# A change to a kernel

A Trainium2 kernel in raw Bass for eight cores. Each change is traced through the code before it is run; then its result is given, and at the end why.

## The inputs

From the reference program:

~~~python
D_MODEL = 1024
BATCH = 1
SEQ = 1024
DEPTH = 1
CHUNK = 64
EPS = 1e-6
SSM_HEADS = 16
SSM_HEAD_DIM = 64
SSM_WIDTH = SSM_HEADS * SSM_HEAD_DIM
SSM_GROUPS = 2
D_STATE = 128
SSM_CONV = 4
XBC_WIDTH = SSM_WIDTH + 2 * SSM_GROUPS * D_STATE
ATTN_HEADS = 16
KV_HEADS = 4
HEAD_DIM = 64
ATTN_WIDTH = ATTN_HEADS * HEAD_DIM
KV_WIDTH = KV_HEADS * HEAD_DIM
WINDOW = 128
WINDOW_CHUNKS = WINDOW // CHUNK
ROPE_DIMS = HEAD_DIM // 4
ROPE_THETA = 500000.0
MIX_WIDTH = SSM_WIDTH + ATTN_WIDTH
IN_WIDTH = SSM_WIDTH + XBC_WIDTH + SSM_HEADS + ATTN_WIDTH + 2 * KV_WIDTH
D_FF = 2816
FFN_CONV = 3
kernel_name = 'hymba_ssd_swa_sink_convglu_block'
_drawn_inputs = setup_inputs
def setup_inputs(seed: int = 0) -> dict:
    key = jax.random.key(seed)
    ks = jax.random.split(key, 20)
    f32 = jnp.float32
    x = jax.random.normal(ks[0], (BATCH, SEQ, D_MODEL), f32)
    offset = jax.random.randint(ks[1], (BATCH, 1), 0, 1024) * CHUNK
    positions = (offset + jnp.arange(SEQ)[None, :]).astype(jnp.int32)
    norm_mix = 1.0 + 0.02 * jax.random.normal(ks[2], (DEPTH, D_MODEL), f32)
    w_in = jax.random.normal(ks[3], (DEPTH, D_MODEL, IN_WIDTH), f32) * D_MODEL ** -0.5
    conv_w = jax.random.normal(ks[4], (DEPTH, SSM_CONV, XBC_WIDTH), f32) * SSM_CONV ** -0.5
    conv_b = 0.02 * jax.random.normal(ks[5], (DEPTH, XBC_WIDTH), f32)
    dt0 = jnp.exp(jax.random.uniform(ks[6], (DEPTH, SSM_HEADS), f32, np.log(1e-3), np.log(1e-1)))
    dt_bias = dt0 + jnp.log(-jnp.expm1(-dt0))
    a_log = jnp.log(jax.random.uniform(ks[7], (DEPTH, SSM_HEADS), f32, 1.0, 16.0))
    d_skip = 1.0 + 0.1 * jax.random.normal(ks[8], (DEPTH, SSM_HEADS), f32)
    ssm_norm = 1.0 + 0.02 * jax.random.normal(ks[9], (DEPTH, SSM_WIDTH), f32)
    q_norm = 1.0 + 0.02 * jax.random.normal(ks[10], (DEPTH, HEAD_DIM), f32)
    k_norm = 1.0 + 0.02 * jax.random.normal(ks[11], (DEPTH, HEAD_DIM), f32)
    sinks = 0.5 * jax.random.normal(ks[12], (DEPTH, ATTN_HEADS), f32)
    w_out = jax.random.normal(ks[13], (DEPTH, MIX_WIDTH, D_MODEL), f32) * MIX_WIDTH ** -0.5
    norm_ffn = 1.0 + 0.02 * jax.random.normal(ks[14], (DEPTH, D_MODEL), f32)
    w_ffn_in = jax.random.normal(ks[15], (DEPTH, D_MODEL, 2 * D_FF), f32) * D_MODEL ** -0.5
    ffn_conv_w = jax.random.normal(ks[16], (DEPTH, FFN_CONV, D_FF), f32) * FFN_CONV ** -0.5
    ffn_conv_b = 0.02 * jax.random.normal(ks[17], (DEPTH, D_FF), f32)
    w_ffn_out = jax.random.normal(ks[18], (DEPTH, D_FF, D_MODEL), f32) * D_FF ** -0.5
    return {'x': x, 'positions': positions, 'norm_mix': norm_mix, 'w_in': w_in,
            'conv_w': conv_w, 'conv_b': conv_b, 'dt_bias': dt_bias, 'a_log': a_log,
            'd_skip': d_skip, 'ssm_norm': ssm_norm, 'q_norm': q_norm, 'k_norm': k_norm,
            'sinks': sinks, 'w_out': w_out, 'norm_ffn': norm_ffn, 'w_ffn_in': w_ffn_in,
            'ffn_conv_w': ffn_conv_w, 'ffn_conv_b': ffn_conv_b, 'w_ffn_out': w_ffn_out}
def setup_inputs(seed=0):
    import zlib
    import numpy as np
    out = dict(_drawn_inputs(seed))
    spreads = {}
    factors = {'norm_mix': 2.829,
     'conv_b': 2.997,
     'ssm_norm': 4.523,
     'q_norm': 8.0,
     'k_norm': 8.0,
     'sinks': 8.0,
     'norm_ffn': 4.507,
     'ffn_conv_b': 6.382,
     'd_skip': 40.526}
    for name, (base, spread) in spreads.items():
        noise = np.random.default_rng([zlib.crc32(name.encode()), seed]).standard_normal(out[name].shape)
        drawn = base * np.exp(spread * noise) if base else spread * noise
        out[name] = __import__('jax').numpy.asarray(drawn.astype(out[name].dtype))
    for name, factor in factors.items():
        out[name] = (out[name] * factor).astype(out[name].dtype)
    return out
~~~

## The kernel

This version passes the check below. Parts that the changes do not touch are left out, as marked.

~~~python
from contextlib import ExitStack
import numpy as np
import concourse.bass as bass
from concourse import mybir
F32 = mybir.dt.float32
F32R = mybir.dt.float32r
I32 = mybir.dt.int32
ACT = mybir.ActivationFunctionType
ALU = mybir.AluOpType
AX = mybir.AxisListType
NCORES = 8
P = 128
L = 1024
D = 1024
NK = D // P
NT = L // P
EPS = 1e-6
PASSES = ("hi", 0), ("hi", 1), ("lo", 0)
SSM_H, SSM_P, SSM_G, STATE, SSM_CONV = 16, 64, 2, 128, 4
# ... lines 20 to 22 left out
ROPE = HD // 4
RH = ROPE // 2
# ... lines 25 to 29 left out
D_FF = 2816
NF = D_FF // P
FFN_CONV = 3
BIG = 1e30
OWN = L // NCORES
HALO = FFN_CONV - 1
NE = OWN + HALO
E0 = L - NE
KEY0 = L - 2 * P
NKEY = L - KEY0
QPAD = 8
NQ, QC0 = OWN + QPAD, L - OWN - QPAD
CC0 = E0 - 4
NC_ = L - CC0
NCH = 256
NCHUNK = L // NCH
PRE_T = KEY0 // P
# ... lines 47 to 59 stand in the diff
BLOCKS = [("B", g) for g in range(SSM_G)] + [("x", j) for j in range(NK)]
UNITS = WINDOWS + BLOCKS + [("attn", m) for m in range(NK)] + [("ssm", m) for m in range(NK)] + FFN_ORDER
# ... lines 62 to 68 stand in the diff
                  ("ffn_b", NF), ("gq", 1), ("gq_pair", 1), ("gk", 1), ("gk_pair", 1), ("dskip", NK), ("valid", NT), ("inv_freq", 1),
                  ("sink", 8), ("sink_halo", 1), ("dt_bias", SSM_H), ("a_log", SSM_H), ("key_mask", CHUNK)):
    VEC[_name] = slice(_n, _n + _w)
    _n += _w
NVEC = _n
CST, _n = {}, 0
for _name, _w in (("ident", P), ("ones", P), ("upto", P), ("after", P), ("pair", P), ("half", 2), ("cap6", NE), ("cap7", NE)):
    CST[_name] = slice(_n, _n + _w)
    _n += _w
NCST = _n
def slot(u):
    return u % EARLY_SLOTS if u < U_OUT else (u - U_OUT) % SLOTS
SLOT_COUNT = [sum(slot(v) == slot(u) for v in range(u + 1)) for u in range(NU)]
BEFORE = [max((v for v in range(u) if slot(v) == slot(u)), default=SPLIT[NB - 1] if u >= U_OUT else None) for u in range(NU)]
USED = [sum(v not in SPLIT for v in range(u + 1)) for u in range(NU)]
class Chain:
    def __init__(self, eng, sem):
        self.eng, self.sem, self.n = eng, sem, 0
    def link(self, ins, meanwhile=lambda: None):
        ins.then_inc(self.sem, 1)
        self.n += 1
        meanwhile()
        self.eng.wait_ge(self.sem, self.n)
# ... lines 92 to 95 left out
def share(nc, ctx, *groups):
    size = lambda group: sum(-(-int(np.prod(shape[1:])) // 8) * 8 for _, shape, _ in group)
    most, out = max(size(g) for g in groups), {}
    for n, group in enumerate(groups):
        last = n == len(groups) - 1
        with ExitStack() as brief:
            stack = ctx if last else brief
            for name, shape, dt in group:
                out[name] = stack.enter_context(nc.sbuf_tensor(name, shape, dt))
            if last and size(group) < most:
                ctx.enter_context(nc.sbuf_tensor(f"rest_of_{group[0][0]}", [P, most - size(group)], F32))
    return out
def build():
# ... lines 109 to 116 left out
    w_d = dram_in("w", [NU, P, D])
    out_d = nc.dram_tensor("out", [OWN, D], F32, kind="ExternalOutput").ap()
    ctx = ExitStack()
    sb = lambda name, shape, dt=F32: ctx.enter_context(nc.sbuf_tensor(name, shape, dt))
    sem = lambda name: ctx.enter_context(nc.semaphore(name))
# ... lines 122 to 129 stand in the diff
    qT, kT, vt, xn = (own[n] for n in ("qT", "kT", "vt", "x_ext_sb"))
    rs_e = [own[f"rs_e{i}"] for i in range(2)]
    xd = [sb(f"xd{n}", [P, NE]) for n in range(2)]
    CT = sb("CT", [P, SSM_G, NE])
    zy = sb("zy", [P, 2, NK, NE])
    zr, yv = zy[:, 0], zy[:, 1]
    flat3 = lambda ap: ap[:, :, :, :].rearrange("p a b c -> p (a b c)")
    token_rs = sb("token_rs", [P, 1])
    eps, power = sb("eps", [P, 1]), sb("power", [P, 17])
    k_ms, k_rs, q_ms, q_rs = sb("k_ms", [P, 8]), sb("k_rs", [P, 8]), sb("q_ms", [P, 17]), sb("q_rs", [P, 17])
    nsink = sb("nsink", [P, 9])
    top, ntop, sink_arg, sink_exp, row_sum, inv = (sb(n, [P, 17]) for n in ("top", "ntop", "sink_arg", "sink_exp", "row_sum", "inv"))
    t1, t2, t3, t4 = (sb(f"dt_{n}", [P, NT, SSM_H]) for n in range(4))
    dt, dA, wx, ea = sb("dt_sb", [P, NT, SSM_H]), sb("dA", [P, NT, SSM_H]), sb("wx", [P, NT, SSM_H]), sb("ea", [P, SSM_H])
    nacs = sb("nacs", [P, 2, SSM_H])
    scan_size = 2 * NT * P + 2 * 4 * NE + 2 * 2 * NE
    late = share(nc, ctx, [("x_sb", [P, NCHUNK, NK, NCH], F32)],
# ... lines 147 to 154 left out
    xall, W, Ce, prob = ([late[f"{n}{i}"] for i in range(2)] for n in ("xall", "W", "Ce", "prob"))
    three = share(nc, ctx,
                  [("pre", [P, SSM_CONV - 1 + L], F32), ("conv", [P, 2, L], F32), ("bt", [P, PRE_T, SSM_G, STATE], F32),
                   ("cb", [P, SSM_G, 2, NE], F32), ("S", [P, SSM_W], F32), ("acsD0", [SSM_H, 2, NE], F32), ("acsD1", [SSM_H, 2, NE], F32),
# ... lines 159 to 168 stand in the diff
    x_sq = [sq.rearrange("p (k t) -> p k t", k=NK) for sq in (flat3(zy)[:, 0:NK * NCH], three["conv"][:, :, :].rearrange("p a b -> p (a b)"))]
    k_wave, q_wave = turns, rest[:, :, 0:NQ]
    first = share(nc, ctx, [("hT", [P, NK, 2, KEY0], F32R)], [(f"raw{s}", [P, D], F32) for s in range(EARLY_SLOTS, SLOTS)])
    end = share(nc, ctx, [("hT_end", [P, NK, 2, NKEY], F32R)], [("mixS", [P, NK, NE], F32), ("xnT", [P, D], F32)])
    hT, hT_end, mixS, xnT = first["hT"], end["hT_end"], end["mixS"], end["xnT"]
    raw = raw + [first[f"raw{s}"] for s in range(EARLY_SLOTS, SLOTS)]
    psum = lambda name, banks: ctx.enter_context(nc.psum_tensor(name, [P, banks, 512], F32))
    pa, pt, pu = psum("ps_proj", 4), psum("ps_turn", 2), psum("ps_attn", 2)
    ident, ones, upto, after, pair, half = (cst[:, CST[n]] for n in ("ident", "ones", "upto", "after", "pair", "half"))
    caps = [cst[:, CST["cap6"]], cst[:, CST["cap7"]]]
    one = lambda name, n=0: vec[:, VEC[name].start + n:VEC[name].start + n + 1]
    tap = lambda b, j: one("conv_w", b * SSM_CONV + j)
# ... lines 181 to 184 left out
    h_chunk = lambda i, part, ks: hT[:, ks, part, chunk_cols(i)] if i else hT_end[:, ks, part, :]
    h_full = x_sb[:, chunk(0)]
    k_half = [slice(0, NK // 2), slice(NK // 2, NK)]
    x_sums = [pu[:, i % 2, 0:NCH] for i in range(NCHUNK)]
    e_sums = pt[:, 0, 0:NE]
    rs_ps = pt[:, 1, 2 * P:3 * P]
    tiles = flat(pt[:, :, :]).rearrange("p (t c) -> p t c", c=P)
    marks = flat(pa[:, 2:, :]).rearrange("p (n c) -> p n c", c=P)
    heads_out = pa[:, 2, :]
    v_tiles = flat(pu[:, :, :]).rearrange("p (n c) -> p n c", c=P)
    k_sums_ps = pu[:, 1, NCH:NCH + 8]
    q_sums_ps = pu[:, 0, 8 * QPAD:8 * QPAD + 17]
    pair_bank = lambda p: pa[:, p % 4, :]
    decay_ps = pu[:, 1, 0:2 * NE]
# ... lines 199 to 206 left out
    pair_ps = [pu[:, 0, 0:8 * QPAD], pa[:, 2, :], pa[:, 3, :]]
    prob_of = [prob[1][:, 0:1, :], prob[0][:, :, :], prob[1][:, :, :]]
    marks_of = [marks[:, 0:1, :], marks, marks]
    vec_in, cst_in, pos_in, wdt_in, xe_in, out_stored = (sem(n) for n in ("vec_in", "cst_in", "pos_in", "wdt_in", "xe_in", "out_stored"))
    x_in = [sem(f"x_in{n}") for n in range(NCHUNK + 1)]
    raw_in = [sem(f"raw_in{n}") for n in range(SLOTS)]
    w_hi_done, w_lo_done, used, split_used, taken = (sem(n) for n in ("w_hi_done", "w_lo_done", "used", "split_used", "taken"))
    eps_set, x_squared, x_scaled, x_halved, x_summed, rms_done, rs_done, h_hi, h_lo = (
        sem(n) for n in ("eps_set", "x_squared", "x_scaled", "x_halved", "x_summed", "rms_done", "rs_done", "h_hi", "h_lo"))
    vector_step, pool_step = sem("vector_step"), sem("pool_step")
    angles, waved = sem("angles"), sem("waved")
    k_sq, k_perm, k_ss, k_ms_done, k_widened, k_rs_turned, k_cos, k_done = (
        sem(n) for n in ("k_sq", "k_perm", "k_ss", "k_ms_done", "k_widened", "k_rs_turned", "k_cos", "k_done"))
    q_sq, q_perm, q_ss, q_ms_done, q_rs_done, q_cos, q_done = (
        sem(n) for n in ("q_sq", "q_perm", "q_ss", "q_ms_done", "q_rs_done", "q_cos", "q_done"))
    v_turned, v_done, c_conv, c_silu = (sem(n) for n in ("v_turned", "v_done", "c_conv", "c_silu"))
    dtw_hi, dtw_lo, dt_mm, dt_copied, dt_turned, dt_abs, dt_exp, dt_one, dt_ln, dA_ready, sums, r_exp, acs_done = (
        sem(n) for n in ("dtw_hi", "dtw_lo", "dt_mm", "dt_copied", "dt_turned", "dt_abs", "dt_exp", "dt_one", "dt_ln", "dA_ready",
                         "sums", "r_exp", "acs_done"))
    s_mm, ntop_done, exp_done, prob_done, prob_turned, probT_done, pv_mm, aT_done = (
        sem(n) for n in ("s_mm", "ntop_done", "exp_done", "prob_done", "prob_turned", "probT_done", "pv_mm", "aT_done"))
    half_done, pre_done, conv_begun, conv_done, silu, turned_x, tile_read, cb_mm, st_mm, st_copied = (
        sem(n) for n in ("half_done", "pre_done", "conv_begun", "conv_done", "silu", "turned_x", "tile_read", "cb_mm", "st_mm", "st_copied"))
    spread_done, decay_mm, seg_done, w_exp, c_exp, W_done, Ce_done, xd_done, y_mm, y_done = (
        sem(n) for n in ("spread_done", "decay_mm", "seg_done", "w_exp", "c_exp", "W_done", "Ce_done", "xd_done", "y_mm", "y_done"))
    z_silu, gated, y_sq, e_added, e_summed, e_rms, e_rs_done, mixS_done = (
        sem(n) for n in ("z_silu", "gated", "y_sq", "e_added", "e_summed", "e_rms", "e_rs_done", "mixS_done"))
# ... lines 234 to 239 stand in the diff
        eng.wait_ge(used, USED[u])
    def wait_raw(eng, u):
        eng.wait_ge(raw_in[slot(u)], 16 * SLOT_COUNT[u])
    def x_dead(eng):
        eng.wait_ge(h_lo, 2 * NCHUNK)
        eng.wait_ge(x_squared, 2 * NCHUNK)
    with ctx, nc.Block() as block:
        @block.sync
        def _(sp):
            def unit(u):
                if BEFORE[u] in SPLIT and slot(u) >= EARLY_SLOTS and u < U_OUT + SLOTS:
                    sp.wait_ge(split_used, NB)
                elif BEFORE[u] in SPLIT:
                    sp.wait_ge(w_lo_done, SPLIT.index(BEFORE[u]) + 1)
                elif BEFORE[u] is not None:
                    wait_used(sp, BEFORE[u])
                sp.dma_start(raw[slot(u)][:, :], w_d[u]).then_inc(raw_in[slot(u)], 16)
# ... lines 257 to 275 left out
            for u in range(EARLY_SLOTS, NU):
# ... lines 277 to 279 left out
                sp.wait_ge((o_left, o_right)[n], 1)
                sp.dma_start(out_d[:, cols], o[:, cols]).then_inc(out_stored, 16)
            sp.wait_ge(out_stored, 32)
        @block.scalar
# ... lines 284 to 292 stand in the diff
                for h in range(2):
                    act.wait_ge(x_in[i + 1 if i else h], 16)
                    nc.scalar.activation(x_sq[i % 2][:, k_half[h]], x_sb[:, chunk(i), k_half[h]], ACT.Square).then_inc(x_squared, 1)
            def h_high(i):
                for h in range(2):
                    act.wait_ge(x_scaled, 2 * i + h + 1)
                    nc.scalar.activation(h_chunk(i, 0, k_half[h]), x_sb[:, chunk(i), k_half[h]], ACT.Copy).then_inc(h_hi, 1)
            def root(dst, sums_):
                return nc.scalar.activation(dst, sums_, ACT.Sqrt, bias=eps[:, :], scale=1.0 / D)
# ... lines 302 to 306 left out
            def gained(dst, src, gain, k, sem_):
                nc.scalar.activation(dst[:, k, :], src[:, k, :], ACT.Copy, scale=one(gain, k)).then_inc(sem_, 1)
            def token_root(n):
                act.wait_ge(e_summed, n + 1)
                root(rs_e[n][:, :], e_sums).then_inc(e_rms, 1)
            def exps(a):
                cs = stat_cols[a]
                act.wait_ge(ntop_done, a + 1)
                for n in range(cs.stop - cs.start):
                    c = slice(cs.start + n, cs.start + n + 1)
                    nc.scalar.activation(prob_of[a][:, n, :], marks_of[a][:, n, :], ACT.Exp, bias=ntop[:, c], scale=q_rs[:, c], accum_out=row_sum[:, c])
                nc.scalar.activation(sink_exp[:, cs], sink_arg[:, cs], ACT.Exp).then_inc(exp_done, 1)
            def copy_probT(a):
                act.wait_ge(prob_turned, a + 1)
                n = 1 if a == 0 else 8
                nc.scalar.activation(probT[:, 0:n, :], marks[:, 0:n, :], ACT.Copy).then_inc(probT_done, 1)
            def conv_begin(b):
# ... lines 324 to 330 left out
                nc.scalar.activation(conv[b % 2][:, :], pre[:, SSM_CONV - 1:], ACT.Identity, bias=one("conv_b", b),
                                     scale=tap(b, SSM_CONV - 1)).then_inc(conv_begun, 1)
# ... lines 333 to 343 left out
            def copy_cb(g):
                act.wait_ge(cb_mm, g + 1)
                nc.scalar.activation(cb[:, g], two(pt[:, 0, 0:2 * NE], NE), ACT.Copy).then_inc(st_copied, 1)
            def copy_state(j):
                act.wait_ge(st_mm, j + 1)
                nc.scalar.activation(S[:, j * P:(j + 1) * P], pt[:, 0, 0:STATE], ACT.Copy).then_inc(st_copied, 1)
            def conv_gate(f):
                act.wait_ge(gate_read, f + 1)
                if f >= 2:
                    act.wait_ge(hidf_done, f - 1)
                nc.scalar.activation(cv[f % 2][:, :], gate_sb[f % 2][:, HALO:], ACT.Identity, bias=one("ffn_b", f),
                                     scale=one("ffn_w", f * FFN_CONV + 2)).then_inc(cv_begun, 1)
            def silu_gate(f):
                act.wait_ge(cv_done, f + 1)
                nc.scalar.activation(cv[f % 2][:, :], cv[f % 2][:, :], ACT.Silu).then_inc(cv_silu, 1)
# ... lines 359 to 366 stand in the diff
            square_x(0)
            square_x(1)
            h_high(1)
            x_root(0)
# ... lines 371 to 378 left out
            nc.scalar.activation(wdt[:, :, 0, :], wdt_raw[:, :, :], ACT.Copy).then_inc(dtw_hi, 1)
# ... lines 380 to 383 left out
            split_hi(0)
            split_hi(1)
            for b in range(2 + NK):
# ... lines 387 to 395 left out
                if b == 1:
                    nc.scalar.activation(ea[:, :], vec[:, VEC["a_log"]], ACT.Exp)
                    act.wait_ge(dt_abs, 1)
                    nc.scalar.activation(t2[:, :, :], t2[:, :, :], ACT.Exp, scale=-1.0).then_inc(dt_exp, 1)
# ... lines 400 to 402 left out
                    nc.scalar.activation(vt[:, :, :], flat(pu[:, :, :])[:, 0:3 * KV_H * HD].rearrange("p (r c) -> p r c", r=3), ACT.Copy).then_inc(v_done, 1)
                if b == 3:
                    wait_used(act, UNIT["z", 7])
# ... lines 406 to 408 left out
                if b == 1:
                    act.wait_ge(sums, 1)
                    nc.scalar.activation(t4[:, 0:PRE_T, :], pt[:, 1, 0:PRE_T * SSM_H].rearrange("p (t h) -> p t h", h=SSM_H), ACT.Exp).then_inc(r_exp, 1)
# ... lines 412 to 414 left out
                if b + 2 < NB:
                    split_hi(b + 2)
# ... lines 417 to 426 left out
            for n, ks in enumerate((range(NK - 1), range(NK - 1, NK))):
# ... lines 428 to 432 left out
                nc.scalar.activation(zr[:, ks.start:ks.stop, :], yv[:, ks.start:ks.stop, :], ACT.Square).then_inc(y_sq, 1)
            split_hi(NB)
            token_root(0)
            for m in range(NK):
# ... lines 437 to 454 stand in the diff
            def inverse_root(dst, src, n):
                c.link(nc.gpsimd.tensor_tensor(dst, src, power[:, 0:n], ALU.pow))
            def add_squares(ks):
                for k in ks:
# ... lines 459 to 462 left out
            def spread_acs(j):
                if j >= 2:
                    pool.wait_ge(decay_mm, j - 1)
                nc.gpsimd.tensor_tensor(acsD[j % 2][:, :, :], over(acsT[:, :], 2), each(cst[0:SSM_H, 2 * j:2 * j + 2], NE), ALU.mult).then_inc(spread_done, 1)
# ... lines 467 to 472 left out
            def skip(j):
# ... lines 474 to 476 left out
                nc.gpsimd.tensor_scalar(xd[j % 2][:, :], conv[j % 2][:, E0:], one("dskip", j), None, ALU.mult).then_inc(xd_done, 1)
            c.link(nc.gpsimd.memset(power[:, :], -0.5))
            for b in range(2 + NK):
                if b == 1:
                    pool.wait_ge(waved, 1)
                    for dst, at, gain in ((k_wave, 0, "gk"), (q_wave, NKEY - NQ, "gq")):
                        nc.gpsimd.tensor_scalar(dst[:, 0], wave[:, 0, at:], one(gain + "_pair"), None, ALU.mult)
                        ins = nc.gpsimd.tensor_scalar(dst[:, 1], wave[:, 1, at:], one(gain), None, ALU.mult)
# ... lines 485 to 505 left out
            pool.dma_start(xn[:, :, :], xe_d).then_inc(xe_in, 16)
# ... lines 507 to 513 left out
                add_squares((m,))
            pool.wait_ge(xn_sq, NK)
            nc.gpsimd.tensor_tensor(zr[:, 0, :], zr[:, 0, :], zr[:, NK - 1, :], ALU.add).then_inc(e_added, 1)
        @block.vector
        def _(dve):
# ... lines 519 to 525 stand in the diff
                for h in range(2):
                    dve.wait_ge(x_squared, 2 * i + h + 1)
                    for k in range(4 * h, 4 * h + 4):
                        ins = nc.vector.tensor_scalar(x_sb[:, chunk(i), k], x_sb[:, chunk(i), k], one("g_mix", k), None, ALU.mult)
                    ins.then_inc(x_scaled, 1)
# ... lines 531 to 534 left out
            def h_low(i, place):
                for h in range(2):
                    dve.wait_ge(h_hi, 2 * place + h + 1)
                    nc.vector.tensor_tensor(h_chunk(i, 1, k_half[h]), x_sb[:, chunk(i), k_half[h]], h_chunk(i, 0, k_half[h]).bitcast(F32), ALU.subtract).then_inc(h_lo, 1)
# ... lines 539 to 578 left out
            def k_finish():
# ... lines 580 to 584 left out
                nc.vector.tensor_tensor(kT[:, :, :], kT[:, :, :], two(pu[:, 0, :], NKEY), ALU.mult).then_inc(k_done, 1)
# ... lines 586 to 646 left out
            def decay_sums():
# ... lines 648 to 651 left out
                nc.vector.tensor_copy(acsT[:, :], pt[0:SSM_H, 1, at:at + NE]).then_inc(acs_done, 1)
                nc.vector.tensor_copy(wx[:, PRE_T:, :], dt[:, PRE_T:, :])
                c.link(nc.vector.tensor_tensor(wx[:, 0:PRE_T, :], t4[:, 0:PRE_T, :], dt[:, 0:PRE_T, :], ALU.mult))
            def take_half(b, n):
                if n:
                    dve.wait_ge(split_used, b + 1)
# ... lines 658 to 662 left out
                nc.vector.tensor_tensor(pre[:, SSM_CONV - 1 + cols.start:SSM_CONV - 1 + cols.stop], pa[:, n, :], rs_x[:, cols], ALU.mult).then_inc(pre_done, 1)
# ... lines 664 to 670 left out
            def read_b(g):
                dve.wait_ge(turned_x, g + 1)
                dve.wait_ge(k_cos, 1)
                nc.vector.tensor_copy(bt[:, :, g, :], tiles[:, 0:PRE_T, :]).then_inc(tile_read, 1)
# ... lines 675 to 694 left out
            def mix_weights(j):
# ... lines 696 to 698 left out
                nc.vector.tensor_tensor(W[j % 2][:, :, :, :], W[j % 2][:, :, :, :], cb[:, g].unsqueeze(2).to_broadcast([P, 2, 2, NE]), ALU.mult).then_inc(W_done, 1)
            def y_add(j):
                dve.wait_ge(y_mm, j + 1)
                dve.wait_ge(xd_done, j + 1)
                nc.vector.tensor_tensor(yv[:, j, :], pu[:, 0, 0:NE], xd[j % 2][:, :], ALU.add).then_inc(y_done, 1)
            def invert_token_rms(n):
                dve.wait_ge(e_rms, n + 1)
# ... lines 706 to 709 left out
            def attn_add(m):
# ... lines 711 to 713 left out
                nc.vector.tensor_tensor(xn[:, m, :], pa[:, m % 4, 0:NE], xn[:, m, :], ALU.add).then_inc(attn_added, 1)
            def ssm_add(m):
                wait_used(dve, UNIT["ssm", m])
                c.link(nc.vector.tensor_tensor(ssm_part[m % 2][:, :], pa[:, m % 4, 0:NE], rs_e[0][:, :], ALU.mult))
                nc.vector.tensor_tensor(xn[:, m, :], ssm_part[m % 2][:, :], xn[:, m, :], ALU.add).then_inc(xn_done, 1)
            def read_gate(f):
                wait_used(dve, UNIT["gate", f])
                if f >= 2:
                    dve.wait_ge(cv_begun, f - 1)
                nc.vector.tensor_tensor(gate_sb[f % 2][:, :], pa[:, f % 2, 0:NE], rs_e[1][:, :], ALU.mult).then_inc(gate_read, 1)
            def convolve_gate(f):
                dve.wait_ge(cv_begun, f + 1)
                for j in (1, 0):
                    ins = nc.vector.scalar_tensor_tensor(cv[f % 2][:, :], gate_sb[f % 2][:, j:j + OWN], one("ffn_w", f * FFN_CONV + j), cv[f % 2][:, :],
                                                         ALU.mult, ALU.add)
                    if j:
# ... lines 730 to 738 stand in the diff
            nc.vector.memset(eps[:, :], EPS).then_inc(eps_set, 1)
            scale_x(0)
            halve_x(0)
            scale_x(1)
# ... lines 743 to 763 left out
            nc.vector.memset(pre[:, 0:SSM_CONV - 1], 0.0)
            dve.wait_ge(dtw_hi, 1)
            nc.vector.tensor_tensor(wdt[:, :, 1, :], wdt_raw[:, :, :], wdt[:, :, 0, :].bitcast(F32), ALU.subtract).then_inc(dtw_lo, 1)
# ... lines 767 to 770 left out
            split_lo(0)
# ... lines 772 to 774 left out
            nc.vector.tensor_tensor(dtT, flat(pt[0:2 * SSM_H, :, :]), rs_x[0:2 * SSM_H, :], ALU.mult).then_inc(dt_copied, 1)
            for b in range(2 + NK):
# ... lines 777 to 816 left out
                if b + 2 < NB:
                    split_lo(b + 2)
# ... lines 819 to 831 left out
            y_add(7)
            dve.wait_ge(y_done, 8)
            gate_y(range(NK - 1, NK))
            split_lo(NB)
# ... lines 836 to 854 stand in the diff
            mm, turn = nc.tensor.matmul, nc.tensor.transpose
            def project(u, ps, tokens, ready=None):
                s = slot(u)
                wait_raw(pe, u)
                for k in range(NK):
                    if ready is not None:
                        pe.wait_ge(ready, k + 1)
                    ins = mm(ps, raw[s][:, k * P:(k + 1) * P], tokens(k), start=k == 0, stop=k == NK - 1)
                ins.then_inc(used, 1)
            def windows(p):
# ... lines 865 to 869 left out
                for u in (2 * p, 2 * p + 1):
                    project(u, pair_bank(p)[:, u % 2 * n:(u % 2 + 1) * n], lambda k: h_full[:, k, c0 - KEY0:c0 - KEY0 + n])
            def sum_x(i):
# ... lines 873 to 877 left out
                for k in range(2):
                    ins = mm(x_sums[i], ones, x_sq[i % 2][:, k], start=k == 0, stop=k == 1)
                ins.then_inc(x_summed, 1)
            def turn_v():
# ... lines 882 to 884 left out
                for r in range(3):
                    for m in range(2):
                        ins = turn(v_tiles[:, 2 * r + m, :], vraw[:, m, r * CHUNK:r * CHUNK + P], ident)
# ... lines 888 to 896 left out
            def k_pairs():
                pe.wait_ge(v_done, 1)
                mm(pu[:, 1, :], pair, flat(kraw[:, :, :]), start=True, stop=True).then_inc(k_perm, 1)
# ... lines 900 to 906 left out
            def q_pairs(a):
                pe.wait_ge(taken, NPAIR)
                pe.wait_ge(k_done, 1)
                mm(pair_ps[a], pair, qraw[:, part_cols(a)], start=True, stop=True).then_inc(q_perm, 1)
# ... lines 911 to 974 left out
            def sum_decays():
# ... lines 976 to 987 left out
                mm(ps[0:SSM_H, n + P:n + 2 * P], cols(PRE_T, PRE_T + 1), ones, start=False, stop=True).then_inc(sums, 1)
            def block_half(b, n):
                weights = {"hi": w_hi[b % 2], "lo": w_lo[b % 2]}
                if n == 0:
                    pe.wait_ge(w_hi_done, b + 1)
# ... lines 993 to 996 left out
                for wt, part_ in PASSES:
                    if wt == "lo" and n == 0:
                        pe.wait_ge(w_lo_done, b + 1)
# ... lines 1000 to 1004 left out
                ins.then_inc(split_used if n else half_done, 1)
# ... lines 1006 to 1029 left out
            def repeat_decays(j):
# ... lines 1031 to 1036 left out
                mm(decay_ps, cst[0:SSM_H, CST["ones"]], flat(acsD[j % 2][:, :, :]), start=True, stop=True).then_inc(decay_mm, 1)
            def scan_out(j):
# ... lines 1039 to 1045 left out
                for h in range(2):
                    rows = slice(h * SSM_P, (h + 1) * SSM_P)
                    ps = pu[rows, 0, 0:NE]
                    mm(ps, xall[j % 2][:, PRE_T, rows], W[j % 2][:, 0, h], start=True, stop=False)
                    mm(ps, xall[j % 2][:, PRE_T + 1, rows], W[j % 2][:, 1, h], start=False, stop=False)
                    ins = mm(ps, S[:, j * P + h * SSM_P:j * P + (h + 1) * SSM_P], Ce[j % 2][:, h], start=False, stop=True)
                ins.then_inc(y_mm, 1)
            def sum_tokens(n):
                pe.wait_ge(e_added, n + 1)
                mm(e_sums, ones, zr[:, 0, :], start=True, stop=True).then_inc(e_summed, 1)
            def attn_out(m):
                if m < 4:
                    pe.wait_ge(aT_done, 3)
                    pe.wait_ge(pre_done, 2 * NB)
                else:
                    pe.wait_ge(attn_added, m - 3)
                project(U_OUT + m, pa[:, m % 4, 0:NE], lambda k: aT[:, k, :])
            def ssm_out(m):
                if m < 4:
                    pe.wait_ge(attn_added, m + 5)
                else:
                    pe.wait_ge(xn_done, m - 3)
                project(UNIT["ssm", m], pa[:, m % 4, 0:NE], lambda k: mixS[:, k, :], None if m else mixS_done)
            def turn_token_rs():
                pe.wait_ge(e_rs_done, 2)
                turn(rs_ps, rs_e[1][:, HALO:], ident).then_inc(rs_turned, 1)
            def turn_xn(m):
                pe.wait_ge(xn_done, m + 1)
                turn(pu[:, m // 4, (m % 4) * P:(m % 4 + 1) * P], xn[:, m, HALO:], ident).then_inc(xn_turned, 1)
            def gate(f):
                if f >= 2:
                    pe.wait_ge(gate_read, f - 1)
# ... lines 1078 to 1099 stand in the diff
            windows(0)
            sum_x(0)
            windows(1)
            windows(2)
# ... lines 1104 to 1160 left out
            scan_out(7)
            for m in range(NK):
                ssm_out(m)
                if m == 0:
# ... lines 1165 to 1180 stand in the diff
    cst = np.zeros((P, NCST), np.float32)
    r = np.arange(P)
    cst[:, CST["ident"]] = np.eye(P)
    cst[:, CST["ones"]] = 1.0
# ... lines 1185 to 1187 left out
    first, second = r[d < RH], r[(d >= RH) & (d < ROPE)]
    cst[first + RH, CST["pair"].start + first] = -1.0
    cst[second - RH, CST["pair"].start + second] = 1.0
    cst[r, CST["half"].start + r // HD] = 1.0
    for t, name in enumerate(("cap6", "cap7")):
        cst[:, CST[name]] = np.where(KEY0 + t * P + r[:, None] <= E0 + np.arange(NE)[None, :], BIG, -BIG)
    return cst
def kernel(x, positions, norm_mix, w_in, conv_w, conv_b, dt_bias, a_log, d_skip, ssm_norm, q_norm, k_norm, sinks, w_out,
           norm_ffn, w_ffn_in, ffn_conv_w, ffn_conv_b, w_ffn_out):
    from concourse.bass_utils import run_bass_kernel_spmd
    arr = lambda a: np.asarray(a)
    w_in, w_out, w_ffn_in, w_ffn_out = (arr(a)[0] for a in (w_in, w_out, w_ffn_in, w_ffn_out))
# ... lines 1200 to 1203 left out
    def by_rows(a):
        return a.reshape(NK, P, P).transpose(1, 0, 2).reshape(P, D)
    units = []
    for kind, n in UNITS:
        cols = slice(n * P, (n + 1) * P)
        if kind == "q":
            units.append(by_rows(w_in[:, Q0 + head_cols[cols]]))
        elif kind in first_col:
            units.append(by_rows(w_in[:, first_col[kind] + n * P:first_col[kind] + (n + 1) * P]))
        elif kind == "attn":
            units.append(by_rows(w_out[SSM_W + head_cols][:, cols]))
        elif kind == "ssm":
            units.append(by_rows(w_out[:SSM_W, cols]))
        elif kind == "down":
            units.append(w_ffn_out[cols])
# ... lines 1219 to 1225 stand in the diff
    by_part = lambda a: arr(a)[0].reshape(-1, P).T
    vec[:, VEC["g_mix"]], vec[:, VEC["g_ffn"]], vec[:, VEC["g_ssm"]] = by_part(norm_mix), by_part(norm_ffn), by_part(ssm_norm)
    blocks = [8, 9, 0, 1, 2, 3, 4, 5, 6, 7, 10, 11]
    cw, cb = arr(conv_w)[0].reshape(SSM_CONV, NBX, P), arr(conv_b)[0].reshape(NBX, P)
    for n, b in enumerate(blocks):
        vec[:, VEC["conv_w"].start + n * SSM_CONV:VEC["conv_w"].start + (n + 1) * SSM_CONV] = cw[:, b].T
        vec[:, VEC["conv_b"].start + n] = cb[b]
    vec[:, VEC["ffn_w"]] = arr(ffn_conv_w)[0].reshape(FFN_CONV, NF, P).transpose(2, 1, 0).reshape(P, NF * FFN_CONV)
# ... lines 1234 to 1238 left out
    vec[:, VEC["dskip"]] = np.repeat(arr(d_skip)[0].reshape(NK, 2), SSM_P, axis=1).T
# ... lines 1240 to 1249 left out
    padded = np.concatenate([np.zeros((L - OWN, D), x.dtype), x])
    pos_padded = np.concatenate([np.zeros(L - OWN, positions.dtype), positions])
    in_maps = []
    for core in range(NCORES):
        xw = padded[core * OWN:core * OWN + L]
        own_vec = vec.copy()
        token = core * OWN - (L - OWN) + np.arange(L)
        own_vec[:, VEC["valid"]] = (token >= 0).astype(np.float32).reshape(NT, P).T
# ... lines 1258 to 1265 left out
~~~

## The check

Each version is built for the chip and then run in the instruction-level simulator with its race detector on. The run must end, and the outputs must be finite and agree with the reference within bounds. A version can fail by a data race, a semaphore race, a deadlock, NaN or inf, wrong values, a read of memory that it has not written, or a refusal by the build. The simulator fills memory that was never written with NaN and refuses most reads of bytes that still belong to an earlier tile. The race detector takes semaphore waits and drains, with what follows from them, as order. Queue order serves between TensorE's matmuls and transposes, except in the row-tile case below; on another engine it does not order a compute instruction's write after an earlier compute instruction's read, whatever the distance. It also counts as data races, when nothing orders them, two engines on one PSUM bank and 32-partition quadrant, reads included; two matmuls from different row tiles of one tiling mode into one bank and quadrant; and two Pool instructions in which different Q7 cores both read or both write the same 16 partitions, the cores being counted from each operand's start partition. A wait on an engine's compute instruction covers its earlier compute instructions. Most reads of SBUF or PSUM bytes last written under another tensor's name are refused, padding included.

## Change 1, to the kernel above

~~~diff
--- before.py
+++ after.py
@@ -47,13 +47,17 @@
 NBX = 2 * SSM_G + NK
 EARLY_SLOTS = 8
 SLOTS = 20
-DOWN_LAG = 1
-FFN_ORDER = []
-for _f in range(NF + DOWN_LAG):
+GROUP = 4
+NG = -(-NF // GROUP)
+WIDTH = [min(GROUP, NF - g * GROUP) * P for g in range(NG)]
+VALUES = [(g, i) for g in range(NG) for i in range(WIDTH[g] // P)]
+FFN_ORDER = [("gate", 0)] + [("value", i) for i in range(GROUP + 1)]
+for _f in range(1, NF + 1):
     if _f < NF:
-        FFN_ORDER += [("gate", _f), ("value", _f)]
-    if _f >= DOWN_LAG:
-        FFN_ORDER += [("down", _f - DOWN_LAG)]
+        FFN_ORDER.append(("gate", _f))
+    if _f + GROUP < NF:
+        FFN_ORDER.append(("value", _f + GROUP))
+    FFN_ORDER.append(("down", _f - 1))
 WINDOWS = [("k", 0), ("k", 1), ("v", 0), ("v", 1), ("C", 0), ("C", 1)] + [("q", n) for n in range(8)] + [("z", n) for n in range(8)]
 COLUMNS = {"k": (KEY0, NKEY), "v": (KEY0, NKEY), "C": (CC0, NC_), "q": (QC0, NQ), "z": (E0, NE)}
 NPAIR = len(WINDOWS) // 2
@@ -62,7 +66,9 @@
 UNIT = {name: n for n, name in enumerate(UNITS)}
 NU = len(UNITS)
 U_OUT = UNIT["attn", 0]
-SPLIT = [UNIT[name] for name in BLOCKS] + [UNIT["down", f] for f in range(NF)]
+SPLIT = [UNIT[name] for name in BLOCKS] + [UNIT[name] for name in FFN_ORDER if name[0] != "gate"]
+SPLIT_NO = {UNITS[u]: n for n, u in enumerate(SPLIT)}
+NBUF = 2
 NB = len(BLOCKS)
 VEC, _n = {}, 0
 for _name, _w in (("g_mix", NK), ("g_ffn", NK), ("g_ssm", NK), ("conv_w", NBX * SSM_CONV), ("conv_b", NBX), ("ffn_w", NF * FFN_CONV),
@@ -122,8 +128,8 @@
     vec, cst = sb("vec_sb", [P, NVEC]), sb("cst_sb", [P, NCST])
     wdt_raw, wdt = sb("wdt_raw", [P, NK, SSM_H]), sb("wdt", [P, NK, 2, SSM_H], F32R)
     raw = [sb(f"raw{n}", [P, D]) for n in range(EARLY_SLOTS)]
-    w_hi = [sb(f"w_hi{n}", [P, D], F32R) for n in range(2)]
-    w_lo = [sb(f"w_lo{n}", [P, D], F32R) for n in range(2)]
+    w_hi = [sb(f"w_hi{n}", [P, D], F32R) for n in range(NBUF)]
+    w_lo = [sb(f"w_lo{n}", [P, D], F32R) for n in range(NBUF)]
     rs_x = sb("rs_x", [P, L])
     own = share(nc, ctx, [("qT", [P, 8 * NQ], F32), ("kT", [P, 2, NKEY], F32), ("vt", [P, 3, KV_H * HD], F32)],
                 [("rs_e0", [P, NE], F32), ("rs_e1", [P, NE], F32), ("x_ext_sb", [P, NK, NE], F32)])
@@ -159,10 +165,12 @@
                    ("acsT", [SSM_H, NE], F32)],
                   [("h2", [P, NK, NE], F32), ("gate0", [P, NE], F32), ("gate1", [P, NE], F32), ("ssm_part0", [P, NE], F32),
                    ("ssm_part1", [P, NE], F32), ("cv0", [P, OWN], F32), ("cv1", [P, OWN], F32), ("hidf0", [P, OWN], F32), ("hidf1", [P, OWN], F32)]
-                  + [(f"hid{n}", [P, 2, OWN], F32R) for n in range(2)] + [("o", [P, D], F32)])
-    pre, bt, cb, S, acsT, h2, o = (three[n] for n in ("pre", "bt", "cb", "S", "acsT", "h2", "o"))
+                  + [(f"hid{n}", [P, 2, OWN], F32R) for n in range(2)] + [("o", [P, D], F32), ("h2s", [P, NK, 2, OWN], F32R)]
+                  + [(f"vsb{n}", [P, GROUP * P], F32) for n in range(2)])
+    pre, bt, cb, S, acsT, h2, o, h2s = (three[n] for n in ("pre", "bt", "cb", "S", "acsT", "h2", "o", "h2s"))
     conv = [three["conv"][:, n, :] for n in range(2)]
-    acsD, gate_sb, ssm_part, cv, hidf, hid = ([three[f"{n}{i}"] for i in range(2)] for n in ("acsD", "gate", "ssm_part", "cv", "hidf", "hid"))
+    acsD, gate_sb, ssm_part, cv, hidf, hid, vsb = ([three[f"{n}{i}"] for i in range(2)]
+                                                   for n in ("acsD", "gate", "ssm_part", "cv", "hidf", "hid", "vsb"))
     before_b = bt[:, :, :, :].rearrange("p t g n -> p (t g n)")
     kraw, vraw = (before_b[:, n * 2 * NKEY:(n + 1) * 2 * NKEY].rearrange("p (m t) -> p m t", m=2) for n in range(2))
     posi, dtT = S[:, 0:NKEY].bitcast(I32), conv[1][0:2 * SSM_H, :]
@@ -234,6 +242,7 @@
     attn_added, xn_done, xn_sq, h2_done, xn_turned, xnT_done = (
         sem(n) for n in ("attn_added", "xn_done", "xn_sq", "h2_done", "xn_turned", "xnT_done"))
     rs_turned, token_rs_done = sem("rs_turned"), sem("token_rs_done")
+    h2_hi, h2_lo, value_copied, value_turned = (sem(n) for n in ("h2_hi", "h2_lo", "value_copied", "value_turned"))
     gate_read, cv_begun, cv_done, cv_silu, hidf_done, hid_hi, hid_lo, left_made, o_left, o_right = (
         sem(n) for n in ("gate_read", "cv_begun", "cv_done", "cv_silu", "hidf_done", "hid_hi", "hid_lo", "left_made", "o_left", "o_right"))
     def wait_used(eng, u):
@@ -284,9 +293,9 @@
         def _(act):
             def split_hi(n):
                 wait_raw(act, SPLIT[n])
-                if n >= 2:
-                    act.wait_ge(split_used, n - 1)
-                nc.scalar.activation(w_hi[n % 2][:, :], raw[slot(SPLIT[n])][:, :], ACT.Copy).then_inc(w_hi_done, 1)
+                if n >= NBUF:
+                    act.wait_ge(split_used, n - NBUF + 1)
+                nc.scalar.activation(w_hi[n % NBUF][:, :], raw[slot(SPLIT[n])][:, :], ACT.Copy).then_inc(w_hi_done, 1)
             def square_x(i):
                 if i >= 2:
                     act.wait_ge(x_summed, i - 1)
@@ -359,8 +368,15 @@
             def hidden_high(f):
                 act.wait_ge(hidf_done, f + 1)
                 if f >= 2:
-                    act.wait_ge(split_used, NB + f - 1)
+                    act.wait_ge(split_used, SPLIT_NO["down", f - 2] + 1)
                 nc.scalar.activation(hid[f % 2][:, 0], hidf[f % 2][:, :], ACT.Copy).then_inc(hid_hi, 1)
+            def h2_high(m):
+                nc.scalar.activation(h2s[:, m, 0, :], xn[:, m, HALO:], ACT.Copy, scale=one("g_ffn", m)).then_inc(h2_hi, 1)
+            def copy_value(g):
+                act.wait_ge(split_used, SPLIT_NO["value", max(v for v in range(NF) if VALUES[v][0] == g)] + 1)
+                if g >= 2:
+                    act.wait_ge(value_turned, g - 1)
+                nc.scalar.activation(vsb[g % 2][:, 0:WIDTH[g]], pa[:, 2 + g % 2, 0:WIDTH[g]], ACT.Copy).then_inc(value_copied, 1)
             def copy_xnT(h):
                 act.wait_ge(xn_turned, NK)
                 nc.scalar.activation(xnT[:, h * 512:(h + 1) * 512], pu[:, h, :], ACT.Copy).then_inc(xnT_done, 1)
@@ -437,18 +453,30 @@
                 act.wait_ge(xn_done, m + 1)
                 gained(h2, xn, "g_ffn", m, h2_done)
                 nc.scalar.activation(zr[:, m, :], xn[:, m, :], ACT.Square).then_inc(xn_sq, 1)
+                h2_high(m)
+                if m in (1, 3):
+                    split_hi(NB + (m + 1) // 2)
             token_root(1)
             copy_xnT(0)
             copy_xnT(1)
+            for n in range(3, GROUP + 1):
+                split_hi(NB + n)
+                if n == 3:
+                    conv_gate(0)
+            copy_value(0)
             for f in range(NF):
-                conv_gate(f)
+                if f and f % GROUP == 0:
+                    copy_value(f // GROUP)
+                if f:
+                    conv_gate(f)
                 if f == 2:
                     act.wait_ge(rs_turned, 1)
                     nc.scalar.activation(token_rs[:, :], rs_ps[:, 0:1], ACT.Copy).then_inc(token_rs_done, 1)
                 silu_gate(f)
                 hidden_high(f)
-                if f + 1 < NF:
-                    split_hi(NB + f + 1)
+                if f + 1 + GROUP < NF:
+                    split_hi(SPLIT_NO["value", f + 1 + GROUP])
+                split_hi(SPLIT_NO["down", f])
         @block.gpsimd
         def _(pool):
             c = Chain(pool, pool_step)
@@ -519,7 +547,7 @@
             c = Chain(dve, vector_step)
             def split_lo(n):
                 dve.wait_ge(w_hi_done, n + 1)
-                nc.vector.tensor_tensor(w_lo[n % 2][:, :], raw[slot(SPLIT[n])][:, :], w_hi[n % 2][:, :].bitcast(F32), ALU.subtract).then_inc(w_lo_done, 1)
+                nc.vector.tensor_tensor(w_lo[n % NBUF][:, :], raw[slot(SPLIT[n])][:, :], w_hi[n % NBUF][:, :].bitcast(F32), ALU.subtract).then_inc(w_lo_done, 1)
             def scale_x(i):
                 if not i:
                     dve.wait_ge(vec_in, 16)
@@ -730,9 +758,13 @@
                         c.link(ins)
                 ins.then_inc(cv_done, 1)
             def hidden(f):
+                g, i = f // GROUP, f % GROUP
                 dve.wait_ge(cv_silu, f + 1)
-                wait_used(dve, UNIT["value", f])
-                nc.vector.tensor_tensor(hidf[f % 2][:, :], cv[f % 2][:, :], pa[:, 2 + f % 2, 0:OWN], ALU.mult).then_inc(hidf_done, 1)
+                dve.wait_ge(value_turned, g + 1)
+                nc.vector.tensor_tensor(hidf[f % 2][:, :], cv[f % 2][:, :], pt[:, g % 2, i * P:(i + 1) * P], ALU.mult).then_inc(hidf_done, 1)
+            def h2_low(m):
+                dve.wait_ge(h2_hi, m + 1)
+                nc.vector.tensor_tensor(h2s[:, m, 1, :], h2[:, m, HALO:], h2s[:, m, 0, :].bitcast(F32), ALU.subtract).then_inc(h2_lo, 1)
             def hidden_low(f):
                 dve.wait_ge(hid_hi, f + 1)
                 nc.vector.tensor_tensor(hid[f % 2][:, 1], hidf[f % 2][:, :], hid[f % 2][:, 0].bitcast(F32), ALU.subtract).then_inc(hid_lo, 1)
@@ -836,19 +868,31 @@
             invert_token_rms(0)
             for m in range(NK):
                 ssm_add(m)
+                if m:
+                    h2_low(m - 1)
+                if m in (2, 4):
+                    split_lo(NB + m // 2)
+            h2_low(NK - 1)
             invert_token_rms(1)
+            read_gate(0)
+            for n in range(3, GROUP + 1):
+                split_lo(NB + n)
+                if n == 3:
+                    convolve_gate(0)
             for f in range(NF):
-                read_gate(f)
-                convolve_gate(f)
+                if f:
+                    read_gate(f)
+                    convolve_gate(f)
                 hidden(f)
                 hidden_low(f)
-                if f + 1 < NF:
-                    split_lo(NB + f + 1)
+                if f + 1 + GROUP < NF:
+                    split_lo(SPLIT_NO["value", f + 1 + GROUP])
+                split_lo(SPLIT_NO["down", f])
             dve.wait_ge(token_rs_done, 1)
             dve.wait_ge(xnT_done, 2)
             for n, (made, done) in enumerate(((left_made, o_left), (split_used, o_right))):
                 cols = slice(n * 512, (n + 1) * 512)
-                dve.wait_ge(made, NB + NF if n else 1)
+                dve.wait_ge(made, len(SPLIT) if n else 1)
                 nc.vector.scalar_tensor_tensor(o[:, cols], pu[:, n, :], token_rs[:, :], xnT[:, cols], ALU.mult, ALU.add).then_inc(done, 1)
         @block.tensor
         def _(pe):
@@ -1078,22 +1122,48 @@
                 else:
                     pe.wait_ge(xn_done, 5 + f)
                 project(UNIT["gate", f], pa[:, f % 2, 0:NE], lambda k: h2[:, k, :], None if f else h2_done)
-            def value(f):
-                if f >= 2:
-                    pe.wait_ge(hidf_done, f - 1)
+            def value(v):
+                g, i = VALUES[v]
+                n, width = SPLIT_NO["value", v], WIDTH[g]
+                per = D // width
+                if i == 0:
+                    pe.wait_ge(xn_done, NK)
+                    if g >= 2:
+                        pe.wait_ge(value_copied, g - 1)
+                pe.wait_ge(w_hi_done, n + 1)
+                for wt, part_ in PASSES:
+                    if wt == "lo":
+                        pe.wait_ge(w_lo_done, n + 1)
+                    w = {"hi": w_hi, "lo": w_lo}[wt][n % NBUF]
+                    for j in range(per):
+                        k = i * per + j
+                        if g == 0:
+                            pe.wait_ge((h2_hi, h2_lo)[part_], k + 1)
+                        ins = mm(pa[:, 2 + g % 2, 0:width], h2s[:, k, part_, :], w[:, j * width:(j + 1) * width],
+                                 start=i == 0 and wt == "hi" and part_ == 0 and j == 0, stop=k == NK - 1 and wt == "lo")
+                ins.then_inc(split_used, 1)
+            def turn_value(g):
+                pe.wait_ge(value_copied, g + 1)
+                if g == 0:
+                    pe.wait_ge(e_rms, 2)
+                elif g == 1:
+                    pe.wait_ge(token_rs_done, 1)
                 else:
-                    pe.wait_ge(xn_done, 7 + f)
-                project(UNIT["value", f], pa[:, 2 + f % 2, 0:OWN], lambda k: h2[:, k, HALO:])
+                    pe.wait_ge(hidf_done, GROUP * (g - 1))
+                for i in range(WIDTH[g] // P):
+                    ins = turn(pt[:, g % 2, i * P:(i + 1) * P], vsb[g % 2][:, i * P:(i + 1) * P], ident)
+                ins.then_inc(value_turned, 1)
             def down(f):
-                pe.wait_ge(w_lo_done, NB + f + 1)
+                n_ = SPLIT_NO["down", f]
+                pe.wait_ge(w_lo_done, n_ + 1)
                 pe.wait_ge(hid_lo, f + 1)
                 if f == 0:
                     pe.wait_ge(xnT_done, 2)
-                last, n_ = f == NF - 1, (NB + f) % 2
+                last = f == NF - 1
                 parts = [(n, o_) for n in range(3) for o_ in range(2)]
                 for n, o_ in sorted(parts, key=lambda part_: part_[1]) if last else parts:
                     tok, w = ((0, w_hi), (0, w_lo), (1, w_hi))[n]
-                    ins = mm(pu[:, o_, :], hid[f % 2][:, tok], w[n_][:, o_ * 512:(o_ + 1) * 512], start=f == 0 and n == 0, stop=last and n == 2)
+                    ins = mm(pu[:, o_, :], hid[f % 2][:, tok], w[n_ % NBUF][:, o_ * 512:(o_ + 1) * 512], start=f == 0 and n == 0, stop=last and n == 2)
                     if last and n == 2 and o_ == 0:
                         ins.then_inc(left_made, 1)
                 ins.then_inc(split_used, 1)
@@ -1165,16 +1235,22 @@
                     sum_tokens(0)
             for m in range(7):
                 turn_xn(m)
+            gate(0)
+            turn_xn(7)
+            sum_tokens(1)
+            for v in range(GROUP + 1):
+                value(v)
             for f in range(NF):
-                gate(f)
-                if f == 0:
-                    turn_xn(7)
-                    sum_tokens(1)
-                value(f)
+                if f:
+                    gate(f)
                 if f == 1:
                     turn_token_rs()
-                if f >= DOWN_LAG:
-                    down(f - DOWN_LAG)
+                if f % GROUP == 0:
+                    turn_value(f // GROUP)
+                if f and f + GROUP < NF:
+                    value(f + GROUP)
+                if f:
+                    down(f - 1)
             down(NF - 1)
     return nc
 def constants():
@@ -1219,7 +1295,10 @@
         elif kind == "gate":
             units.append(by_rows(w_ffn_in[:, cols]))
         else:
-            units.append(by_rows(w_ffn_in[:, D_FF + n * P:D_FF + (n + 1) * P]))
+            g, i = VALUES[n]
+            per = D // WIDTH[g]
+            tile = w_ffn_in[i * per * P:(i + 1) * per * P, D_FF + g * GROUP * P:D_FF + g * GROUP * P + WIDTH[g]]
+            units.append(tile.reshape(per, P, WIDTH[g]).transpose(1, 0, 2).reshape(P, D))
     w = np.ascontiguousarray(np.stack(units))
     w_dt = np.ascontiguousarray(w_in[:, DT0:DT0 + SSM_H].reshape(NK, P, SSM_H).transpose(1, 0, 2))
     vec = np.zeros((P, NVEC), np.float32)
~~~

### Trace

1. The hunks, in the diff's order.
 - Unit order: `GROUP`, `NG`, `WIDTH`, `VALUES` and a new `FFN_ORDER`.
 - `SPLIT` takes the value units as well as the down units. `SPLIT_NO` and `NBUF = 2` are new.
 - `w_hi` and `w_lo` are allocated `NBUF` times.
 - The late group of `three` gains `h2s` and `vsb0`, `vsb1`.
 - Semaphores `h2_hi`, `h2_lo`, `value_copied`, `value_turned` are added.
 - ACT: `split_hi` counts with `NBUF`, `hidden_high` waits on `SPLIT_NO`, `h2_high` and `copy_value` are new, and splits move into the `m` loop and after `copy_xnT`.
 - DVE: `split_lo`, `hidden` (now reading `pt`), `h2_low`, and splits in the `m` loop.
 - PE: `value` writes `pa` banks 2 and 3 with tokens on partitions, `turn_value` writes `pt`, `down` is renumbered, and the main order changes.
 - Host: the value tiles are repacked.

2. Index tables. NF = 22, so NG = 6, `WIDTH` = 512 five times and then 256, and `VALUES` has 5*4 + 2 = 22 entries. `FFN_ORDER` is gate 0, values 0 to 4, then gate f, value f+4, down f-1. At f = 17 it names value 21, the last; at f = 22 only down 21. All 66 units appear once. For width 512, `per` = 2 and k = 2i+j reaches 7; for width 256, `per` = 4 and k = 4i+j reaches 7. The host tile reshapes (per, 128, width) to (128, 1024), which agrees with `w[:, j * width:(j + 1) * width]`. This is consistent.

3. Does the growth of `three` fit? In floats, rounded to 8, the early group is pre 1032, conv 2048, bt 1536, cb 520, S 1024, acsD 2*264, acsT 136: 6824. The late group was h2 1040, gate 272, ssm_part 272, cv 256, hidf 256, hid 512, o 1024: 3632. It gains 2048 + 1024, giving 6704. That is below 6824, so the filler shrinks and the footprint does not grow.

4. Who owned the `h2s` bytes before? They lie at floats 3632 to 5680, over bt, cb and S. `h2_high(m)` runs after `act.wait_ge(xn_done, m + 1)`. `xn_done` comes from `ssm_add`, after `wait_used` for an ssm unit issued on PE after `scan_out(7)`. PE had waited on the scan weights by then, and Trainium matmuls complete in program order (the Trainium skill, "TensorE: Matmul & The Clock Gate"). The old reads are over. `h2_low` waits for `h2_hi` m+1, and the ACT write of `h2` precedes that increment on the same engine, so its input is covered too.

5. Order of the split numbers. NB = 2 + 8 = 10. Numbers 10 to 14 are values 0 to 4, then 15 is value 5, 16 is down 0, 17 is value 6, 18 is down 1. ACT issues 10 before `token_root(0)`, 11 at m = 1, 12 at m = 3, then 13 and 14, then per f the value f+5 and the down f. DVE issues the same sequence. PE consumes values 0 to 4 and then value 5, down 0. The numberings agree. Whether each wait can be met where it now stands is a separate question.

6. What does each early split wait for? The line is `act.wait_ge(split_used, n - NBUF + 1)`.
 - n = 10 waits for 9 and n = 11 waits for 10. The blocks give `split_used` one each through `ins.then_inc(split_used if n else half_done, 1)`, ten in all, so both are met.
 - n = 12, issued at m = 3 as `split_hi(NB + (m + 1) // 2)`, waits for 12 - 2 + 1 = 11. The eleventh increment is the last line of `value(0)`.

7. Can `value(0)` finish while ACT stands at m = 3? The PE order is `ssm_out` 0 to 7, `turn_xn` 0 to 6, `gate(0)`, `turn_xn(7)`, `sum_tokens(1)`, then `value(v)`. `gate(0)` is a `project` with `None if f else h2_done`, so inside it `pe.wait_ge(ready, k + 1)` asks for `h2_done` = 8 at k = 7. `h2_done` is incremented only by ACT's `gained(h2, xn, "g_ffn", m, h2_done)`, once per m. Before the split at m = 3, ACT has issued it for m = 0, 1, 2, 3, so it stands at 4. PE passes k = 0 to 3 and stops at k = 4.

8. Does another route release ACT? The value for m = 4 is issued after the split on the same ACT queue, which is held at the semaphore wait. `value(0)` itself asks for `xn_done` 8, and for `h2_hi` and `h2_lo` up to 2. `h2_hi` comes from the same stopped loop, where it also stands at 4, which covers that. DVE reaches `split_lo(NB + 2)` at m = 4 and waits for `w_hi_done` 13, which ACT has not given, so `xn_done` stops at 5 as well. Three engines are closed in a ring. The other printed increments of `split_used` are in `down`, later on PE still. With two split buffers, only numbers 10 and 11 can be prepared before a value product runs.

9. Could anything fail before that? Up to m = 3 the new operations are ACT copies from `xn` into an F32R tile, DVE subtracts in SBUF, and split 11. Split 11 writes `w_hi[1]` after `split_used` 10, with block 9 finished. Its `split_lo` at m = 2 waits for `w_hi_done` 12. No unordered pair shows here. PE's reads of `xn` in `turn_xn` are only reads beside ACT's reads.

10. The rest, briefly. `turn_value(0)` writes `pt` bank 0 after `e_rms` 2, so the root has read `e_sums`. `turn_value(1)` writes bank 1 after `token_rs_done`. Group 2 waits for `hidf_done` 4, all readers of group 0. `copy_value(g)` waits for the split number of the group's last value. These close on paper but lie beyond the stop. The four new semaphores keep the printed list below the 256 on the core, of which some are reserved (the Trainium skill, "Trainium Architecture — The Big Picture").

11. Weighing: the tables, space and aliasing close. The ring at m = 3 does not depend on timing: ACT needs `split_used` 11, PE needs `h2_done` 8 before it can give it, and ACT holds the missing four increments behind its own wait. The forecast is a deadlock on every schedule.

Verdict before the run: it deadlocks (chance of passing: 3 in 100).

### Result

The version deadlocked.

~~~text
DeadlockException: Deadlock detected!
simulate(): machine quiescent with 5 timeline(s) still parked — deadlock:
  Core 0: PE waits for DVE, DVE waits for ACT, ACT waits for PE.
  Core 0: PE is stuck at I-3583 (EventSemaphore, just before kernel.py:1118): xn_done (Sem218) is 5 and must be >= 6. DVE I-1584 (TensorTensor, kernel.py:746) would add 1, but comes 5 instructions after I-1579, where DVE is stuck; 2 more instructions would add to it.
  Core 0: DVE is stuck at I-1579 (EventSemaphore, just before kernel.py:550): w_hi_done (Sem131) is 12 and must be >= 13. ACT I-551 (Activation, kernel.py:298) would add 1, but comes 1 instruction after I-550, where ACT is stuck; 41 more instructions would add to it.
  Core 0: ACT is stuck at I-550 (EventSemaphore, just before kernel.py:298): split_used (Sem134) is 10 and must be >= 11. PE I-3623 (Matmult, kernel.py:1142) would add 1, but comes 40 instructions after I-3583, where PE is stuck; 43 more instructions would add to it.
  Core 0: SP is stuck at I-183 (EventSemaphore, just before kernel.py:265): used (Sem133) is 38 and must be >= 39. PE I-3604 (Matmult, kernel.py:906) would add 1, but comes 21 instructions after I-3583, where PE is stuck; 21 more instructions would add to it.
  Core 0: PL is stuck at I-989 (EventSemaphore, just before kernel.py:487): xn_sq (Sem219) is 4 and must be >= 5. ACT I-554 (Activation, kernel.py:455) would add 1, but comes 4 instructions after I-550, where ACT is stuck; 3 more instructions would add to it.
~~~

## Trying a fix

Steps 6 to 8 found the ring: `split_hi(NB + 2)` at `m = 3` needs `split_used` 11, ACT's line. The run shows PE stopped sooner, in `turn_xn(5)` on `xn_done` 6. Split 12 must leave both `m` loops; a third buffer would cost unproved space.

~~~diff
--- before.py
+++ after.py
@@ -455,10 +455,10 @@
                 nc.scalar.activation(zr[:, m, :], xn[:, m, :], ACT.Square).then_inc(xn_sq, 1)
                 h2_high(m)
-                if m in (1, 3):
-                    split_hi(NB + (m + 1) // 2)
+                if m == 1:
+                    split_hi(NB + 1)
             token_root(1)
             copy_xnT(0)
             copy_xnT(1)
-            for n in range(3, GROUP + 1):
+            for n in range(2, GROUP + 1):
                 split_hi(NB + n)
                 if n == 3:
@@ -871,10 +871,10 @@
                 if m:
                     h2_low(m - 1)
-                if m in (2, 4):
-                    split_lo(NB + m // 2)
+                if m == 2:
+                    split_lo(NB + 1)
             h2_low(NK - 1)
             invert_token_rms(1)
             read_gate(0)
-            for n in range(3, GROUP + 1):
+            for n in range(2, GROUP + 1):
                 split_lo(NB + n)
                 if n == 3:
~~~

All eight `h2_done`, `h2_hi` and `xn_done` increments now precede split 12, so `value(0)` can give `split_used` 11. Splits 13 and 14 then follow values 1 and 2, and `read_gate(0)` precedes the splits on DVE. Numbering and space stay unchanged. The remaining risk is a race or wrong value in the later value, transpose and down path, which the first run never reached; its waits close on paper. Chance of passing: 86 in 100.

The patched version passed the check.

The run confirms in the simulator, not on a chip, that the ring is gone and that the value, transpose and down steps behind it end with correct outputs. The patch cures the fault. Splits 10 and 11 still come before `value(0)`; only the high and low splits of number 12 leave the `m` loops, and they now wait for `value(0)`. The other place to mend is the buffer count, `NBUF`, at the price of SBUF, which would have to be freed or shared first; `block_half`, which picks its buffers with `b % 2`, and the block splits, which count with `NBUF`, would then have to be made to agree. No run tested either pair of edits alone.

## Why change 1 failed

A split into a double buffer may be issued ahead only as far as the product that frees its buffer can run without work queued behind that split. The rule comes from `act.wait_ge(split_used, n - NBUF + 1)`. Before the change, split `NB` was the only split of an FFN unit ahead of the FFN loop, and its release came from the blocks; the `m` loops held no split at all.

The cycle is in the program's own waits, so a chip would hang as well (not run); the Trainium skill's page on debugging hangs names unsatisfiable semaphore waits as a cause.

The trace in hindsight. The forecast was right, and steps 6 to 8 decided it. Step 7 is false in "PE passes k = 0 to 3 and stops at k = 4": its own order puts `turn_xn(5)` before `gate(0)`, so PE reaches no `h2_done` wait. Step 11's "PE needs `h2_done` 8" is a true requirement of `gate(0)`, but not where PE stops; the link in the message is PE to DVE through `xn_done`, whose stop at 5 step 8 did give. The failing run does not settle step 10; the run of the patched version settles those `pt` hand-overs for the simulator only.

To carry over. When splits into a double buffer are moved ahead of the products that free it, compute for each one the release count it waits for and check that the increment does not need work queued behind that wait on the same engine or on an engine it holds.
